# A change to a kernel

A Trainium2 kernel in raw Bass. Each change is traced through the code before it is run; then its result is given, and at the end why.

## The inputs

From the reference program:

~~~python
D_MODEL = 1024
BATCH = 1
SEQ = 512
DEPTH = 2
GRID_W = 64
CTX_LEN = 256
N_MIXERS = 4
EPS = 1e-6
ROPE_THETA = 10000.0
Q_BLOCK = 128
FNET_GROUPS = 8
FNET_GROUP_DIM = D_MODEL // FNET_GROUPS
DIFF_HEAD_DIM = 64
DIFF_HEADS = D_MODEL // (2 * DIFF_HEAD_DIM)
HGRN_EXPAND = 128
HGRN_HEADS = D_MODEL // HGRN_EXPAND
HGRN_HEAD_V = D_MODEL // HGRN_HEADS
HGRN_FORGET_DIM = HGRN_HEADS * HGRN_EXPAND
HGRN_CHUNK = 64
GQA_HEAD_DIM = 128
GQA_Q_HEADS = D_MODEL // GQA_HEAD_DIM
GQA_KV_HEADS = 2
GQA_GROUP = GQA_Q_HEADS // GQA_KV_HEADS
D_FF = -(-8 * D_MODEL // (3 * 256)) * 256
N_FNET_LAYERS = len(range(0, DEPTH, N_MIXERS))
N_DIFF_LAYERS = len(range(1, DEPTH, N_MIXERS))
N_HGRN_LAYERS = len(range(2, DEPTH, N_MIXERS))
N_GQA_LAYERS = len(range(3, DEPTH, N_MIXERS))
DEPTH_2 = 1
N_META = 16
CHUNK = 128
PAD = CHUNK - N_META
D_SSD = 2 * D_MODEL
SSD_HEAD_DIM = 64
H_SSD = D_SSD // SSD_HEAD_DIM
SSD_GROUPS = 4
D_STATE = 128
CONV_K = 4
H_ATT = 16
ATT_HEAD_DIM = 64
def setup_inputs(seed=0):
    out = dict(first_inputs(seed))
    for name, value in second_inputs(seed + 1).items():
        if name != "x":
            out[name + "_2"] = value
    return out
def setup_inputs(seed=0):
    import zlib
    import numpy as np
    out = dict(_drawn_inputs(seed))
    spreads = {}
    factors = {'fnet_b_out': 6.073, 'diff_q_gain': 8.0, 'diff_k_gain': 8.0, 'diff_subln_gain': 4.311}
    for name, (base, spread) in spreads.items():
        noise = np.random.default_rng([zlib.crc32(name.encode()), seed]).standard_normal(out[name].shape)
        drawn = base * np.exp(spread * noise) if base else spread * noise
        out[name] = __import__('jax').numpy.asarray(drawn.astype(out[name].dtype))
    for name, factor in factors.items():
        out[name] = (out[name] * factor).astype(out[name].dtype)
    return out
~~~

## The kernel

This version passes the check below. Parts that the changes do not touch are left out, as marked.

~~~python
from contextlib import ExitStack
import numpy as np
import concourse.bass as bass
from concourse import mybir
F32 = mybir.dt.float32
ALU = mybir.AluOpType
ACT = mybir.ActivationFunctionType
AX = mybir.AxisListType
P = 128
D = 1024
KC = D // P
LAT, CTX, META = 512, 256, 16
NT = LAT // P
ROWS = LAT + CTX
F = 2816
PAIRS = F // 256
GROUPS = [(0, 4), (4, 8), (8, 11)]
HEADS = 8
DH = 64
EPS = 1e-6
LAM_INIT = 0.8 - 0.6 * float(np.exp(-0.3))
SG = 4
COL_Z, COL_X, COL_B, COL_C, COL_DT = 0, 2048, 4096, 4608, 5120
COL_ZA, COL_Q, COL_K, COL_V, COL_F, COL_G = 5152, 6176, 7200, 8224, 9248, 9264
NR = 3
NEG = -1e30
ROW_C, ROW_CC, ROW_NG, ROW_FB, ROW_NP, ROW_SN, ROW_GB, ROW_SUB, ROW_QG, ROW_KG, N_A = 0, 8, 16, 48, 56, 64, 80, 96, 97, 98, 99
ROW_ADA, ROW_CB, N_B = 0, 96, 120
N_C = 96
(K_ID, K_ONE, K_BLK, K_UP, K_LOW, K_NEG, K_DFT, K_COS, K_SIN, N_K) = (0, 128, 256, 384, 512, 640, 768, 1024, 1536, 2048)
def constants():
# ... lines 32 to 43 left out
    col = np.tile(np.arange(64, dtype=np.float32), LAT // 64)
# ... lines 45 to 47 left out
    k[:, K_COS:K_COS + LAT] = np.tile(np.cos(ang), (4, 1))
    k[:, K_SIN:K_SIN + LAT] = np.tile(np.concatenate([-np.sin(ang), np.sin(ang)]), (2, 1))
    def dft(n):
        j = np.arange(n)
        a = 2 * np.pi * (np.outer(j, j) % n) / n
        t = np.stack([np.cos(a), -np.sin(a)], axis=1) / np.sqrt(n * P)
        return np.ascontiguousarray(t.reshape(n // P, P, 2 * n).transpose(1, 0, 2).reshape(P, -1), np.float32)
# ... lines 55 to 79 left out
def ada1_blocks(p):
    return [2 * p, 2 * p + 1] + ([22, 23] if p == PAIRS - 1 else [])
# ... lines 82 to 102 left out
def kernel_body(nc, io, kt_d, dl_d, dc_d, out, dump=None, stage=99):
    PLAN = stream_plan()
    N_OF = {key: n for n, key in enumerate(PLAN)}
    STEPS = step_plan()
    T_OF = {key: t for t, (key, _) in enumerate(STEPS)}
# ... lines 108 to 139 left out
    with ExitStack() as ctx:
        here = [ctx]
        def sb(name, shape, dt=F32):
            return here[-1].enter_context(nc.sbuf_tensor(name, shape, dt))
        def sem(name):
            return ctx.enter_context(nc.semaphore(name))
        bank = [ctx.enter_context(nc.psum_tensor(f"bank{i}", [P, 512], F32)) for i in range(4, 8)]
        two = [ctx.enter_context(nc.psum_tensor(f"two{i}", [P, 1024], F32)) for i in range(2)]
        bank = [two[0][:, 0:512], two[0][:, 512:1024], two[1][:, 0:512], two[1][:, 512:1024]] + [b[:, :] for b in bank]
# ... lines 149 to 165 left out
        lamt = sb("lamt", [P, DH])
        lams = sb("lams", [P, 8])
        gpost = sb("gpost", [P, D])
        ring = sb("ring", [P, NR, KC, 256])
        def phase():
            s = ExitStack()
            here.append(s)
            return s
        def leave():
            here.pop().close()
# ... lines 176 to 182 left out
        rowA, rowB, rowC = sb("rowA", [N_A, P]), sb("rowB", [N_B, P]), sb("rowC", [N_C, P])
        dftL = sb("dftL", [P, NT, 2, LAT])
        dftC = sb("dftC", [P, 2, 2, CTX])
        fa = sb("fa", [P, 2, 6, 256])
# ... lines 187 to 192 left out
        phase()
        kT = sb("kT", [P, HEADS, ROWS])
        qT = sb("qT", [P, HEADS, LAT])
        V = sb("V", [P, 6, D])
        krot = sb("krot", [P, LAT])
        kraw = sb("kraw", [P, LAT])
        prob = sb("prob", [P, 2, 2, ROWS])
        WT = sb("WT", [P, 6, LAT])
# ... lines 201 to 205 left out
        ALL = LAT + META
# ... lines 207 to 221 left out
        BT = sb("BT", [P, 4, ALL])
# ... lines 223 to 245 left out
        PT = sb("PT", [P, 2, 5 * P])
# ... lines 247 to 252 left out
        gsb, gab = sb("gsb", [P, 2, LAT]), sb("gab", [P, 2, LAT])
        orow = sb("orow", [P, 4, D])
        leave()
        leave()
        leave()
        s_load, s_tab, s_x = sem("s_load"), sem("s_tab"), sem("s_x")
        s_x2, s_dft, s_small = sem("s_x2"), sem("s_dft"), sem("s_small")
        ring_ready = [sem(f"ring_ready{i}") for i in range(NR)]
        s_cols_t, s_cols = sem("s_cols_t"), sem("s_cols")
        s_cond, s_xt, s_xlat, s_xctx, s_meta_t, s_meta = sem("s_cond"), sem("s_xt"), sem("s_xlat"), sem("s_xctx"), sem("s_meta_t"), sem("s_meta")
        ada_done, ada_taken, s_mult = sem("ada_done"), sem("ada_taken"), sem("s_mult")
        n_sq, n_used, n_sum, n_ln, n_rstd, h_ready = sem("n_sq"), sem("n_used"), sem("n_sum"), sem("n_ln"), sem("n_rstd"), sem("h_ready")
        tile_done = sem("tile_done")
        f_a, f_acopy, f_y, f_ycopy = sem("f_a"), sem("f_acopy"), sem("f_y"), sem("f_ycopy")
        r_tmp, r_res = sem("r_tmp"), sem("r_res")
        g_silu, g_hid = sem("g_silu"), sem("g_hid")
        v_chain, a_chain = sem("v_chain"), sem("a_chain")
        s_dump = sem("s_dump")
        k_sq, k_sum, k_rstd, k_norm, k_rot, k_done = sem("k_sq"), sem("k_sum"), sem("k_rstd"), sem("k_norm"), sem("k_rot"), sem("k_done")
        v_copy, v_copyd, s_lam, s_lamx = sem("v_copy"), sem("v_copyd"), sem("s_lam"), sem("s_lamx")
        a_s, a_max, a_exp, a_w, a_wt, a_wtc, a_pv, a_sq, a_ms, a_rs, a_o = (sem(x) for x in (
            "a_s", "a_max", "a_exp", "a_w", "a_wt", "a_wtc", "a_pv", "a_sq", "a_ms", "a_rs", "a_o"))
        (c_in, c_acc, c_out, c_t, c_tev, z_act, x_act, x_dve, m_gate, m_mix, o_act) = (sem(x) for x in (
            "c_in", "c_acc", "c_out", "c_t", "c_tev", "z_act", "x_act", "x_dve", "m_gate", "m_mix", "o_act"))
        (d_zero, d_raw, d_biased, d_u, d_w, d_ln, d_expa, d_adt, d_sums, d_dec, d_ct, d_cta) = (sem(x) for x in (
            "d_zero", "d_raw", "d_biased", "d_u", "d_w", "d_ln", "d_expa", "d_adt", "d_sums", "d_dec", "d_ct", "d_cta"))
        (p_lseg, p_xdt, p_xds, p_xd, e_seg, e_exp, e_cb, e_cbm, e_m, e_y, e_yoff, e_st, e_h, e_gated, e_ss, e_rs, e_un, e_t, e_tev) = (sem(x) for x in (
            "p_lseg", "p_xdt", "p_xds", "p_xd", "e_seg", "e_exp", "e_cb", "e_cbm", "e_m", "e_y", "e_yoff", "e_st", "e_h",
            "e_gated", "e_ss", "e_rs", "e_un", "e_t", "e_tev"))
        (b_one, b_k, b_q, b_s, b_max, b_exp, b_pt, b_pta, b_ptd, b_o, b_y, b_yt, b_ytev) = (sem(x) for x in (
            "b_one", "b_k", "b_q", "b_s", "b_max", "b_exp", "b_pt", "b_pta", "b_ptd", "b_o", "b_y", "b_yt", "b_ytev"))
        (o_ss, o_rs, o_xt, o_fin, s_out) = (sem(x) for x in ("o_ss", "o_rs", "o_xt", "o_fin", "s_out"))
        block = ctx.enter_context(nc.Block())
        class Chain:
            def __init__(self, eng, s):
                self.eng, self.s, self.n = eng, s, 0
            def __call__(self, ins):
                self.n += 1
                ins.then_inc(self.s, 1)
            def wait(self):
                self.eng.wait_ge(self.s, self.n)
        def blocks_used(key):
            if key[0] == "ada":
                return ada_done, 24 * key[1] + key[2] + 1
            for t, (_, ends) in enumerate(STEPS):
                if key in ends:
                    return tile_done, 2 * t + 2
            raise KeyError(key)
# ... lines 301 to 332 left out
        def conv_tile(kind, key, j):
            return {"B": 2 * key[1], "C": 4 + 2 * key[1], "xs": 8 + 4 * key[1] + (2 * key[2] if len(key) > 2 else 0)}[kind] + j
        def halves(with_ctx):
            return [(0, LAT, 0), (LAT, ROWS, 1)] if with_ctx else [(0, LAT, 0)]
        NORM_SQ = {0: 0, 1: KC, 2: 2 * KC, 3: 3 * KC, 4: 4 * KC}
        last_stage = stage
        def steps_in(layer, lo, hi):
            return [("in", layer, p, j) for p in range(lo, hi) for j in range(2)]
        @block.sync
        def _(sp):
# ... lines 343 to 345 left out
            def stream(n):
                key = PLAN[n]
                if n >= NR:
                    s, v = blocks_used(PLAN[n - NR])
                    sp.wait_ge(s, v)
                w, r0, kc, c0 = source(key)
                sp.dma_start(ring[:, n % NR, 0:kc, :],
                             w[r0:r0 + kc * P, c0:c0 + 256].rearrange("(c p) n -> p c n", p=P)) \
                    .then_inc(ring_ready[n % NR], 16)
# ... lines 355 to 375 left out
            if stage < 4:
# ... lines 377 to 379 left out
                return
            for i in range(NT):
                sp.wait_ge(o_fin, 2 * i + 2)
                sp.dma_start(out[0, i * P:(i + 1) * P, :], orow[:, i, :]).then_inc(s_out, 16)
            sp.wait_ge(s_out, 16 * NT)
        @block.tensor
        def _(pe):
            used = [0]
            step = [0]
            def weights(key):
                n = used[0]
                assert PLAN[n] == key, (PLAN[n], key)
                used[0] += 1
                pe.wait_ge(ring_ready[n % NR], 16 * (n // NR + 1))
                return ring[:, n % NR]
            def begin(key):
                t = step[0]
                assert STEPS[t][0] == key, (STEPS[t][0], key)
                step[0] += 1
                if t >= 2:
                    for w in banks_read(t - 2):
                        pe.wait_ge(*w)
                return t % 2
            def tile(s, half, parts, extra):
                n = len(parts)
                for i, (w, r, wait) in enumerate(parts):
                    if wait is not None:
                        pe.wait_ge(*wait)
                    m = nc.tensor.matmul(bank[3 * s + half], w, r[:, 0:LAT], start=i == 0, stop=i == n - 1)
                if extra:
                    for i, (w, r, _) in enumerate(parts):
                        m = nc.tensor.matmul(bank[3 * s + 2][:, 256 * half:256 * half + extra], w,
                                             r[:, LAT:LAT + extra], start=i == 0, stop=i == n - 1)
                m.then_inc(tile_done, 1)
            def ada_block(layer, b):
                w = weights(("ada", layer, b))
                i = 24 * layer + b
                if i >= 2:
                    pe.wait_ge(ada_taken, i - 1)
                for j in range(2):
                    for kc in range(KC):
                        m = nc.tensor.matmul(bank[6 + b % 2][:, 2 * j:2 * j + 2], w[:, kc, P * j:P * j + P],
                                             cond[:, kc, :], start=kc == 0, stop=kc == KC - 1)
                m.then_inc(ada_done, 1)
            def norm_sums(i, with_ctx):
                for kc in range(KC):
                    pe.wait_ge(n_sq, NORM_SQ[i] + kc + 1)
                    for a, b, half in halves(with_ctx):
                        m = nc.tensor.matmul(bank[6 + half][:, 0:b - a], ones, sq[:, kc % 2, a:b],
                                             start=kc == 0, stop=kc == KC - 1)
                    m.then_inc(n_used, 1)
# ... lines 431 to 439 left out
            for kc in range(KC):
                if kc >= 2:
                    pe.wait_ge(s_xlat, kc - 1)
                    pe.wait_ge(s_xctx, kc - 1)
                for i in range(NT):
                    nc.tensor.transpose(bank[3 * (kc % 2)][:, i * P:(i + 1) * P], xraw[:, i, kc * P:(kc + 1) * P], ident)
                for i in range(2):
# ... lines 447 to 469 left out
            def dft_rows(g):
# ... lines 471 to 475 left out
                lat, cx = bank[3 + g % 2], bank[5]
                for i in range(NT):
                    for j in range(2):
                        m = nc.tensor.matmul(lat, fa[:, g % 2, i, P * j:P * j + P], dftL[:, i, j, :],
                                             start=i + j == 0, stop=i + j == NT)
                m.then_inc(f_y, 1)
                if g:
# ... lines 483 to 503 left out
            def ffn(layer, first_h):
                extra = CTX if layer == 0 else 0
                for lo, hi in GROUPS:
                    for p in range(lo, hi):
                        wg = weights(("gate", layer, p))
                        wu = weights(("up", layer, p))
                        for j in range(2):
                            s = begin(("in", layer, p, j))
                            for half, w in ((0, wg), (1, wu)):
                                first = p == 0 and j == 0 and half == 0
                                tile(s, half, [(w[:, kc, P * j:P * j + P], hT[:, kc, :],
                                                (h_ready, first_h + kc + 1) if first else None)
# ... lines 516 to 536 left out
            def stat(i, with_ctx):
                pe.wait_ge(k_sq, i + 1)
                if i:
                    pe.wait_ge(k_rstd, i)
                else:
                    pe.wait_ge(n_rstd, 6)
                for a, b, half in halves(with_ctx):
                    m = nc.tensor.matmul(bank[6 + half][:, 0:b - a], blk, sq[:, i % 2, a:b], start=True, stop=True)
                m.then_inc(k_sum, 1)
# ... lines 546 to 564 left out
            for cb in (2, 3):
                for w in banks_read(T_OF[("dv", cb)]):
                    pe.wait_ge(*w)
            pe.wait_ge(k_done, 16)
            pe.wait_ge(k_rstd, 16)
            def scores(u):
                h, i = u // NT, u % NT
                for c in range(2):
                    if u:
                        pe.wait_ge(a_exp, 2 * (u - 1) + c + 1)
                    r = slice(DH * c, DH * c + DH)
                    nc.tensor.matmul(two[c][:, 0:LAT], qT[r, h, i * P:(i + 1) * P], kT[r, h, 0:LAT], start=True, stop=True)
                    nc.tensor.matmul(two[c][:, LAT:ROWS], qT[r, h, i * P:(i + 1) * P], kT[r, h, LAT:ROWS],
                                     start=True, stop=True).then_inc(a_s, 1)
            def turn(u):
                pe.wait_ge(a_w, u + 1)
                for c in range(2):
                    if u:
                        pe.wait_ge(a_wtc, 2 * (u - 1) + c + 1)
                    for i in range(3):
                        m = nc.tensor.transpose(bank[4 + c][:, i * P:(i + 1) * P], prob[:, u % 2, 1, (3 * c + i) * P:(3 * c + i + 1) * P], ident)
                    m.then_inc(a_wt, 1)
            def head_stat(h):
                pe.wait_ge(a_sq, h + 1)
                if h:
                    pe.wait_ge(a_rs, h)
                nc.tensor.matmul(bank[7], ones, sq[:, h % 2, 0:LAT], start=True, stop=True).then_inc(a_ms, 1)
            scores(0)
            for u in range(4 * HEADS):
                if u + 1 < 4 * HEADS:
                    scores(u + 1)
                turn(u)
                h, i = u // NT, u % NT
                if i == 1 and h:
                    head_stat(h - 1)
                if i == NT - 1:
                    pe.wait_ge(a_wtc, 2 * u + 2)
                    if h:
                        pe.wait_ge(a_o, h)
                    for i in range(6):
                        m = nc.tensor.matmul(bank[6], V[:, i, h * P:(h + 1) * P], WT[:, i, :], start=i == 0, stop=i == 5)
                    m.then_inc(a_pv, 1)
            head_stat(HEADS - 1)
            pe.wait_ge(a_exp, 8 * HEADS)
            pe.wait_ge(a_wtc, 8 * HEADS)
            pe.wait_ge(a_o, HEADS)
            for cb in range(4):
                s = begin(("dout", cb))
                w = weights(("dout", cb))
                for j in range(2):
                    tile(s, j, [(w[:, kc, P * j:P * j + P], hT[:, kc, :], None) for kc in range(KC)], 0)
            if stage == 2:
                return
            norm_sums(3, False)
            ffn(1, 3 * KC)
            if stage == 3:
                return
            for kc in range(KC):
                pe.wait_ge(n_sq, NORM_SQ[4] + kc + 1)
                nc.tensor.matmul(bank[6], ones, sqb[:, kc % 2, 0:LAT], start=kc == 0, stop=kc == KC - 1)
                nc.tensor.matmul(bank[7][:, 0:META], ones, sqb[:, kc % 2, LAT:ALL], start=kc == 0, stop=kc == KC - 1) \
                    .then_inc(n_used, 1)
            pe.wait_ge(n_rstd, 9)
# ... lines 628 to 635 left out
            def gemm(key, extra):
                s = begin(key)
                w = weights(key)
                for j in range(2):
                    tile(s, j, [(w[:, kc, P * j:P * j + P], uT[:, kc, :], None) for kc in range(KC)], extra)
            def rows_gemm(key, src, extra):
                s = begin(key)
                w = weights(key)
                for i in range(NT + (extra > 0)):
                    n = P if i < NT else extra
                    for kc in range(KC):
                        m = nc.tensor.matmul(bank[3 * s + i // 2][0:n, 256 * (i % 2):256 * (i % 2) + 256],
                                             src[:, kc, i * P:i * P + n], w[:, kc, :], start=kc == 0, stop=kc == KC - 1)
                m.then_inc(tile_done, 2)
            def b_rows(g):
                pe.wait_ge(c_out, g + 1)
                if g:
                    pe.wait_ge(c_tev, g)
                else:
                    pe.wait_ge(d_cta, 1)
                for i in range(3):
                    nc.tensor.transpose(bank[6][:, i * P:(i + 1) * P], BT[:, g, META + i * P:META + (i + 1) * P], ident)
                nc.tensor.transpose(bank[6][0:META, 3 * P:4 * P], BT[:, g, 0:META], ident).then_inc(c_t, 1)
            gemm(("B", 0), META)
            gemm(("B", 1), META)
            pe.wait_ge(d_adt, 1)
            for i in range(NT):
                nc.tensor.matmul(bank[6][:, 32 * i:32 * i + 32], upper, adt[:, i, :], start=True, stop=True)
            for i in range(3):
# ... lines 665 to 667 left out
            nc.tensor.matmul(bank[6][0:META, 320:352], lower[0:META, 0:META], adt[0:META, 4, :], start=True, stop=True).then_inc(d_sums, 1)
            for i in range(NT):
                c = slice(i * P, (i + 1) * P)
                nc.tensor.matmul(bank[7][0:16, c], logf[0:META, 4, :], ones[0:META, :], start=True, stop=False)
# ... lines 672 to 681 left out
            def ssd(g):
                n0 = 4 * g
                for j in range(4):
                    i = 8 + 4 * g + j
                    pe.wait_ge(c_out, i + 1)
                    pe.wait_ge(c_tev, 4 + 2 * (4 * g + j) if g + j else 4)
                    if g and j == 0:
                        pe.wait_ge(e_tev, 4 * g)
                    for k in range(NT):
                        nc.tensor.transpose(bank[6][:, k * P:(k + 1) * P], cacc[:, i % 2, META + k * P:META + (k + 1) * P], ident)
                    nc.tensor.transpose(bank[7][0:META, 0:P], cacc[:, i % 2, 0:META], ident).then_inc(c_t, 1)
# ... lines 693 to 697 left out
                def segments(i):
                    pe.wait_ge(p_lseg, n0 + i + 1)
                    if i:
                        pe.wait_ge(e_exp, n0 + i)
                    for h in range(8):
                        m = nc.tensor.matmul(two[0][:, h * P:(h + 1) * P], lseg[:, h * P:(h + 1) * P], upper, start=True, stop=True)
                    m.then_inc(e_seg, 1)
                def products(i):
                    if i:
                        pe.wait_ge(e_m, n0 + i)
                    nc.tensor.matmul(bank[2][:, 0:P], BT[:, g, META + i * P:META + (i + 1) * P], CTt[:, g, i * P:(i + 1) * P],
                                     start=True, stop=True).then_inc(e_cb, 1)
                def back(n):
                    pe.wait_ge(e_un, n + 1)
                    if n:
                        pe.wait_ge(e_tev, n)
                    for j in range(4):
                        m = nc.tensor.transpose(bank[6][:, j * P:(j + 1) * P], yrow[:, n % 2, j * P:(j + 1) * P], ident)
                    m.then_inc(e_t, 1)
                segments(0)
                products(0)
                for i in range(NT):
                    n = n0 + i
                    pe.wait_ge(e_h, n + 1)
# ... lines 722 to 749 left out
            def spans(i):
                n = META + (i + 1) * P
                return [(0, min(n, 512))] + ([(512, n)] if n > 512 else [])
            def fox_scores(u):
                f, i, h = u // 16, u // 4 % 4, u % 4
                S = two[u % 2]
                if u >= 2:
                    pe.wait_ge(b_exp, u - 1)
                n = META + (i + 1) * P
                for a, b in spans(i):
                    nc.tensor.matmul(S[:, a:b], qA[0:DH + 2, h, i * P:(i + 1) * P], kA[0:DH + 2, h, a:b], start=True, stop=False)
                    o = max(a, n - P)
                    m = nc.tensor.matmul(S[:, o:b], ident, negm[:, o - (n - P):b - (n - P)], start=False, stop=True)
                m.then_inc(b_s, 1)
            def fox_turn(u):
                f, i, h = u // 16, u // 4 % 4, u % 4
                pe.wait_ge(b_exp, u + 1)
                if u:
                    pe.wait_ge(b_pta, u)
                    pe.wait_ge(b_ptd, u)
                for j in range(i + 1):
                    nc.tensor.transpose(bank[4][:, j * P:(j + 1) * P], probA[:, u % 2, META + j * P:META + (j + 1) * P], ident)
                nc.tensor.transpose(bank[5][0:META, 0:P], probA[:, u % 2, 0:META], ident).then_inc(b_pt, 1)
            def fox_out(u):
                f, i, h = u // 16, u // 4 % 4, u % 4
                pe.wait_ge(b_pta, u + 1)
                pe.wait_ge(b_ptd, u + 1)
                if h == 0 and u:
                    pe.wait_ge(b_y, u // 4)
                o = bank[7][:, 64 * h:64 * h + 64]
                nc.tensor.matmul(o, PT[0:META, u % 2, 4 * P:5 * P], vA[0:META, 4, 64 * h:64 * h + 64], start=True, stop=False)
                for j in range(i + 1):
                    m = nc.tensor.matmul(o, PT[:, u % 2, j * P:(j + 1) * P], vA[:, j, 64 * h:64 * h + 64], start=False, stop=j == i)
                m.then_inc(b_o, 1)
            def fox_back(v):
                pe.wait_ge(b_y, v + 1)
                if v:
                    pe.wait_ge(b_ytev, v)
                for j in range(2):
                    m = nc.tensor.transpose(bank[6][:, j * P:(j + 1) * P], yA[:, j * P:(j + 1) * P], ident)
                m.then_inc(b_yt, 1)
            for f in range(4):
# ... lines 792 to 804 left out
                for u in range(16 * f, 16 * f + 16):
# ... lines 806 to 808 left out
                    if u > 16 * f:
                        fox_out(u - 1)
                    if u % 4 == 1 and u > 16 * f + 1:
                        fox_back(u // 4 - 1)
                fox_out(16 * f + 15)
# ... lines 814 to 831 left out
            for cb in range(4):
                rows_gemm(("wo", cb), mg, 0)
            for i in range(2 * NT):
                if i >= 2:
                    pe.wait_ge(o_fin, i - 1)
# ... lines 837 to 841 left out
        def _(act):
            link = Chain(act, a_chain)
            def rows(dst, a, n, src):
                act.dma_start(dst[a:a + n, :], src).then_inc(s_tab, 16)
# ... lines 846 to 877 left out
            def norm(i, with_ctx, ready=None):
# ... lines 879 to 887 left out
                for a, b, half in halves(with_ctx):
                    link(nc.scalar.activation(rstd[:, a:b], bank[6 + half][:, 0:b - a], ACT.Ln, bias=epsc[:], scale=1.0 / D))
                    link.wait()
                    nc.scalar.activation(rstd[:, a:b], rstd[:, a:b], ACT.Exp, scale=-0.5).then_inc(n_rstd, 1)
            act.wait_ge(s_xlat, KC)
            act.wait_ge(s_xctx, KC)
# ... lines 894 to 950 left out
            def finish(i):
# ... lines 952 to 955 left out
                for a, b, half in halves(with_ctx):
                    link(nc.scalar.activation(rstd[:, a:b], bank[6 + half][:, 0:b - a], ACT.Ln, bias=epsc[:], scale=1.0 / DH))
                    link.wait()
                    m = nc.scalar.activation(rstd[:, a:b], rstd[:, a:b], ACT.Exp, scale=-0.5)
                    if with_ctx and half == 0:
                        link(m)
                m.then_inc(k_rstd, 1)
                act.wait_ge(k_norm, i + 1)
                if i:
                    act.wait_ge(k_done, i)
                for q in range(4):
                    o = 32 * (q ^ 1)
# ... lines 968 to 977 left out
            for cb in range(4):
                t = T_OF[("dv", cb)]
                act.wait_ge(tile_done, 2 * t + 2)
                nc.scalar.activation(V[:, 2:4, 256 * cb:256 * cb + 256], bank[3 * (t % 2) + 1].rearrange("p (a n) -> p a n", a=2), ACT.Copy) \
                    .then_inc(v_copy, 1)
            def weights_of(u):
                for c in range(2):
                    act.wait_ge(a_max, 2 * u + c + 1)
                    if u >= 2:
                        act.wait_ge(a_wt, 2 * (u - 1))
                    nc.scalar.activation(prob[:, u % 2, c, :], two[c][:, 0:ROWS], ACT.Exp, bias=attmx[:, u % 2, c, 1:2],
                                         scale=DH ** -0.5, accum_out=attmx[:, u % 2, c, 2:3]).then_inc(a_exp, 1)
            def head_end(h):
                act.wait_ge(a_pv, h + 1)
                nc.scalar.activation(sq[:, h % 2, 0:LAT], bank[6], ACT.Square).then_inc(a_sq, 1)
                act.wait_ge(a_ms, h + 1)
                if h:
                    act.wait_ge(a_o, h)
                link(nc.scalar.activation(rstd[:, 0:LAT], bank[7], ACT.Ln, bias=epsc[:], scale=1.0 / P))
                link.wait()
                nc.scalar.activation(rstd[:, 0:LAT], rstd[:, 0:LAT], ACT.Exp, scale=-0.5).then_inc(a_rs, 1)
            act.wait_ge(s_lam, 1)
            nc.scalar.activation(lams[:, 2:4], lams[:, 4:6], ACT.Exp).then_inc(s_lamx, 1)
            act.wait_ge(k_done, 16)
            weights_of(0)
            for u in range(4 * HEADS):
                if u + 1 < 4 * HEADS:
                    weights_of(u + 1)
                h, i = u // NT, u % NT
                act.wait_ge(a_wt, 2 * u + 1)
                if i == 0 and h:
                    act.wait_ge(a_pv, h)
                nc.scalar.activation(WT[:, 0:3, i * P:(i + 1) * P], bank[4][:, 0:3 * P].rearrange("p (a n) -> p a n", a=3), ACT.Copy) \
                    .then_inc(a_wtc, 1)
                if i == 1 and h:
                    head_end(h - 1)
            head_end(HEADS - 1)
            if stage == 2:
                return
            norm(3, False, lambda kc: (r_res, 32 + kc + 1))
            ffn(1)
            if stage == 3:
                return
            for kc in range(KC):
                act.wait_ge(r_res, 56 + kc + 1)
                k = NORM_SQ[4] + kc
                act.wait_ge(n_used, k - 1)
                link(nc.scalar.activation(sqb[:, kc % 2, 0:LAT], xT[:, kc, 0:LAT], ACT.Square))
                nc.scalar.activation(sqb[:, kc % 2, LAT:ALL], metaT[:, kc, :], ACT.Square).then_inc(n_sq, 1)
            act.wait_ge(n_used, NORM_SQ[4] + KC)
            for a, b, half in ((0, LAT, 0), (LAT, ALL, 1)):
                link(nc.scalar.activation(rstdb[:, a:b], bank[6 + half][:, 0:b - a], ACT.Ln, bias=epsc[:], scale=1.0 / D))
                link.wait()
                nc.scalar.activation(rstdb[:, a:b], rstdb[:, a:b], ACT.Exp, scale=-0.5).then_inc(n_rstd, 1)
            nc.scalar.activation(expa[:], alog[:], ACT.Exp).then_inc(d_expa, 1)
            act.wait_ge(d_biased, 1)
            nc.scalar.activation(dtu, dta, ACT.Exp, scale=-1.0).then_inc(d_u, 1)
            act.wait_ge(d_w, 1)
            nc.scalar.activation(dtl, dtw, ACT.Ln).then_inc(d_ln, 1)
            def conv_in(kind, key):
                t = T_OF[key]
                act.wait_ge(tile_done, 2 * t + 2)
                for j in range(2):
                    i = conv_tile(kind, key, j)
                    if i >= 2:
                        act.wait_ge(c_acc, i - 1)
                    else:
                        act.wait_ge(d_zero, 1)
                    link(nc.scalar.activation(cin[:, i % 2, 3:3 + META], bank[3 * (t % 2) + 2][:, 256 * j:256 * j + META], ACT.Copy))
                    nc.scalar.activation(cin[:, i % 2, 3 + META:3 + ALL], bank[3 * (t % 2) + j], ACT.Copy).then_inc(c_in, 1)
# ... lines 1048 to 1060 left out
            def conv(kind, key):
                conv_in(kind, key)
                conv_out(kind, key)
            conv("B", ("B", 0))
            act.wait_ge(d_sums, 1)
            link(nc.scalar.activation(dec[:, 0:320], bank[6][:, 0:320], ACT.Exp))
            nc.scalar.activation(dec[0:META, 320:352], bank[6][0:META, 320:352], ACT.Exp).then_inc(d_dec, 1)
            act.wait_ge(d_ct, 1)
            link(nc.scalar.activation(ckT[:, META:ALL], bank[7][0:16, :], ACT.Copy, scale=-8.0))
# ... lines 1070 to 1074 left out
            for g in range(SG):
                for j in range(2):
                    t = T_OF[("z", g, j)]
                    act.wait_ge(tile_done, 2 * t + 2)
                    if g and j == 0:
                        act.wait_ge(e_gated, 4 * g)
                    for i in range(2):
# ... lines 1082 to 1092 left out
                def decay_exp(i):
                    n = 4 * g + i
                    act.wait_ge(e_seg, n + 1)
                    if n >= 2:
                        act.wait_ge(e_y, n - 1)
                    nc.scalar.activation(Mt[:, i % 2].rearrange("p a n -> p (a n)"), two[0][:, :], ACT.Exp).then_inc(e_exp, 1)
                decay_exp(0)
                for i in range(NT):
                    n = 4 * g + i
                    if i + 1 < NT:
                        decay_exp(i + 1)
                    act.wait_ge(e_gated, n + 1)
# ... lines 1105 to 1107 left out
                    link.wait()
                    link(nc.scalar.activation(stt4[:, 2:3], stt4[:, 1:2], ACT.Exp, scale=-0.5))
                    link.wait()
                    nc.scalar.activation(yrow[:, i % 2, :], yrow[:, i % 2, :], ACT.Copy, scale=stt4[:, 2:3]).then_inc(e_un, 1)
            for f in range(4):
# ... lines 1113 to 1132 left out
                def fox_exp(u):
                    i, h = u // 4 % 4, u % 4
                    n = META + (i + 1) * P
                    act.wait_ge(b_max, u + 1)
                    if u >= 2:
                        act.wait_ge(b_pt, u - 1)
                    if h == 0 and u >= 16:
                        act.wait_ge(b_y, u // 4 - 3)
                    nc.scalar.activation(probA[:, u % 2, 0:n], two[u % 2][:, 0:n], ACT.Exp, bias=amx[:, u % 2, 1:2],
                                         scale=DH ** -0.5, accum_out=asum[:, i, h:h + 1]).then_inc(b_exp, 1)
                fox_exp(16 * f)
# ... lines 1144 to 1174 left out
            link.wait()
            nc.scalar.activation(stt4[:, 4:8], stt4[:, 4:8], ACT.Exp, scale=-0.5).then_inc(o_rs, 1)
        @block.vector
        def _(dve):
# ... lines 1179 to 1183 left out
            def take_ada(layer, b):
                dve.wait_ge(ada_done, 24 * layer + b + 1)
                o = 48 * layer + 2 * b
                nc.vector.tensor_tensor(ada[layer][:, 2 * b:2 * b + 2, :],
                                        bank[6 + b % 2][:, 0:4].rearrange("p (a n) -> p a n", a=2),
                                        colB[:, o:o + 2].unsqueeze(2).broadcast_to([P, 2, 2]), ALU.add).then_inc(ada_taken, 1)
            def multipliers(i):
                layer, w = i // 2, i % 2
                dve.wait_ge(ada_taken, 24 * layer + 12 * w + 8)
                nc.vector.scalar_tensor_tensor(out=mult[:, i], in0=ada[layer][:, 24 * w + 8:24 * w + 16, :], scalar=1.0,
                                               in1=colA[:, ROW_NG + 8 * i:ROW_NG + 8 * i + 8].unsqueeze(2).broadcast_to([P, KC, 2]),
                                               op0=ALU.add, op1=ALU.mult).then_inc(s_mult, 1)
                dve.wait_ge(s_mult, i + 1)
            def modulated(i, with_ctx):
                layer, w = i // 2, i % 2
                end = ROWS if with_ctx else LAT
                dve.wait_ge(n_rstd, {0: 2, 1: 4, 2: 6, 3: 7}[i])
                for kc in range(KC):
                    link(nc.vector.tensor_tensor(hT[:, kc, 0:end], xT[:, kc, 0:end], rstd[:, 0:end], ALU.mult))
                    if kc:
                        scale_shift(i, kc - 1, with_ctx)
                scale_shift(i, KC - 1, with_ctx)
            def scale_shift(i, kc, with_ctx):
                layer, w = i // 2, i % 2
                link.wait()
                for a, b, half in halves(with_ctx):
                    m = nc.vector.tensor_scalar(hT[:, kc, a:b], hT[:, kc, a:b], mult[:, i, kc, half:half + 1],
                                                ada[layer][:, 24 * w + kc, half:half + 1], ALU.mult, ALU.add)
                m.then_inc(h_ready, 1)
# ... lines 1213 to 1242 left out
            def residual(t, layer, piece, cb, with_ctx):
                s = t % 2
                dve.wait_ge(tile_done, 2 * t + 2)
                for j in range(2):
                    m = 2 * cb + j
                    for a, b, half in halves(with_ctx):
                        src = bank[3 * s + 2][:, 256 * j:256 * j + 256] if half else bank[3 * s + j]
                        i = nc.vector.scalar_tensor_tensor(out=xT[:, m, a:b], in0=src, scalar=ada[layer][:, 8 * piece + m, half:half + 1],
                                                           in1=xT[:, m, a:b], op0=ALU.mult, op1=ALU.add)
                        if with_ctx and not half:
                            link(i)
                    i.then_inc(r_res, 1)
# ... lines 1255 to 1283 left out
            def normed(i):
# ... lines 1285 to 1301 left out
                link.wait()
                nc.vector.tensor_tensor(dst[:, h, 0:LAT], dst[:, h, 0:LAT], krot[:], ALU.add).then_inc(k_done, 1)
            for i in range(16):
                normed(i)
# ... lines 1306 to 1312 left out
            for j in range(2):
                link(nc.vector.tensor_tensor_reduce(lamt[:], lamv[:, 2 * j * DH:(2 * j + 1) * DH], lamv[:, (2 * j + 1) * DH:(2 * j + 2) * DH],
                                                    1.0, 0.0, ALU.mult, ALU.add, lams[:, j:j + 1]))
                link.wait()
            nc.vector.tensor_copy(lams[:, 4:6], lams[:, 0:2]).then_inc(s_lam, 1)
            dve.wait_ge(s_lamx, 1)
            link(nc.vector.tensor_tensor(lams[:, 0:1], lams[:, 3:4], lams[:, 2:3], ALU.subtract))
            link.wait()
            link(nc.vector.tensor_scalar(lams[:, 6:7], lams[:, 0:1], -LAM_INIT, None, ALU.add))
            link(nc.vector.tensor_scalar(lamt[:, 0:1], colA[:, ROW_SUB:ROW_SUB + 1], 1.0 - LAM_INIT, None, ALU.mult))
            def combine(u):
                dve.wait_ge(a_exp, 2 * u + 2)
                m = attmx[:, u % 2]
                link(nc.vector.reciprocal(m[:, :, 3:4], m[:, :, 2:3]))
                link.wait()
                link(nc.vector.tensor_scalar(m[:, 1, 3:4], m[:, 1, 3:4], lams[:, 6:7], None, ALU.mult))
                link(nc.vector.tensor_scalar(prob[:, u % 2, 0, :], prob[:, u % 2, 0, :], m[:, 0, 3:4], None, ALU.mult))
                link.wait()
                nc.vector.scalar_tensor_tensor(out=prob[:, u % 2, 1, :], in0=prob[:, u % 2, 1, :], scalar=m[:, 1, 3:4],
                                               in1=prob[:, u % 2, 0, :], op0=ALU.mult, op1=ALU.add).then_inc(a_w, 1)
            def maxima(u):
                for c in range(2):
                    dve.wait_ge(a_s, 2 * u + c + 1)
                    m = attmx[:, u % 2, c]
                    link(nc.vector.tensor_reduce(m[:, 0:1], two[c][:, 0:ROWS], AX.X, ALU.max))
                    link.wait()
                    nc.vector.tensor_scalar(m[:, 1:2], m[:, 0:1], -DH ** -0.5, None, ALU.mult).then_inc(a_max, 1)
            def head_out(h):
                dve.wait_ge(a_rs, h + 1)
                nc.vector.scalar_tensor_tensor(out=hT[:, h, 0:LAT], in0=bank[6], scalar=lamt[:, 0:1], in1=rstd[:, 0:LAT],
                                               op0=ALU.mult, op1=ALU.mult).then_inc(a_o, 1)
            maxima(0)
            for u in range(4 * HEADS):
                if u + 1 < 4 * HEADS:
                    maxima(u + 1)
                combine(u)
                h, i = u // NT, u % NT
                dve.wait_ge(a_wt, 2 * u + 2)
                dve.wait_ge(a_wtc, 2 * u + 1)
                if i == 0 and h:
                    dve.wait_ge(a_pv, h)
                nc.vector.tensor_copy(WT[:, 3:6, i * P:(i + 1) * P], bank[5][:, 0:3 * P].rearrange("p (a n) -> p a n", a=3)).then_inc(a_wtc, 1)
                if i == 2 and h:
                    head_out(h - 1)
            head_out(HEADS - 1)
            for cb in range(4):
                residual(T_OF[("dout", cb)], 1, 2, cb, False)
            if stage == 2:
                return
            modulated(3, False)
            ffn(1)
            if stage == 3:
                return
            dve.wait_ge(n_rstd, 9)
            for kc in range(KC):
                gain = colA[:, ROW_NP + kc:ROW_NP + kc + 1]
                link(nc.vector.scalar_tensor_tensor(out=uT[:, kc, 0:LAT], in0=xT[:, kc, 0:LAT], scalar=gain, in1=rstdb[:, 0:LAT],
                                               op0=ALU.mult, op1=ALU.mult))
                nc.vector.scalar_tensor_tensor(out=uT[:, kc, LAT:ALL], in0=metaT[:, kc, :], scalar=gain, in1=rstdb[:, LAT:ALL],
                                               op0=ALU.mult, op1=ALU.mult).then_inc(h_ready, 1)
            dve.wait_ge(d_raw, 1)
            dve.wait_ge(d_zero, 2)
            link(nc.vector.tensor_tensor(dtr[:, 0:4, :], bank[6][:, 0:192].rearrange("p (a n) -> p a n", a=4),
# ... lines 1376 to 1421 left out
            def wide(x, n, k):
                return x.unsqueeze(2).broadcast_to([n, 8, k])
            def heads(x):
                return x.rearrange("p (h d) -> p h d", h=8)
            for g in range(SG):
# ... lines 1427 to 1438 left out
                def keep(n):
                    dve.wait_ge(e_t, n + 1)
                    c = ROW_SN + 4 * (n // 4)
                    nc.vector.tensor_tensor(ysT[:, 4 * (n // 4):4 * (n // 4) + 4, (n % 4) * P:(n % 4 + 1) * P],
                                            bank[6].rearrange("p (a n) -> p a n", a=4),
                                            colA[:, c:c + 4].unsqueeze(2).broadcast_to([P, 4, P]), ALU.mult).then_inc(e_tev, 1)
                for i in range(NT):
                    n = 4 * g + i
                    y = yrow[:, i % 2, :]
# ... lines 1448 to 1478 left out
            for f in range(4):
# ... lines 1480 to 1503 left out
                def fox_max(u):
                    i = u // 4 % 4
                    dve.wait_ge(b_s, u + 1)
                    link(nc.vector.tensor_reduce(amx[:, u % 2, 0:1], two[u % 2][:, 0:META + (i + 1) * P], AX.X, ALU.max))
                    link.wait()
                    if u >= 2:
                        dve.wait_ge(b_exp, u - 1)
                    nc.vector.tensor_scalar(amx[:, u % 2, 1:2], amx[:, u % 2, 0:1], -DH ** -0.5, None, ALU.mult).then_inc(b_max, 1)
# ... lines 1512 to 1524 left out
                def fox_keep(v):
                    i = v % 4
                    dve.wait_ge(b_yt, v + 1)
                    nc.vector.tensor_copy(yaT[:, 2 * f:2 * f + 2, i * P:(i + 1) * P], bank[6][:, 0:256].rearrange("p (a n) -> p a n", a=2)) \
                        .then_inc(b_ytev, 1)
                fox_max(16 * f)
                for u in range(16 * f, 16 * f + 16):
# ... lines 1532 to 1537 left out
                    nc.vector.tensor_copy(PT[0:META, u % 2, 4 * P:5 * P], bank[5][0:META, 0:P]).then_inc(b_ptd, 1)
                    if h == 0 and u > 16 * f:
                        fox_gate(u // 4 - 1)
                    if h == 2 and u > 16 * f + 2:
                        fox_keep(u // 4 - 1)
                fox_gate(4 * f + 3)
# ... lines 1544 to 1562 left out
            dve.wait_ge(tile_done, 2 * T_OF[("wo", 3)] + 2)
            for i in range(NT):
                nc.vector.tensor_tensor_reduce(junk[:, D * i:D * i + D], orow[:, i, :], orow[:, i, :], 1.0, 0.0, ALU.mult, ALU.add, stt4[:, i:i + 1]) \
                    .then_inc(o_ss, 1)
            dve.wait_ge(o_rs, 1)
            for i in range(NT):
                link(nc.vector.scalar_tensor_tensor(out=orow[:, i, :], in0=orow[:, i, :], scalar=stt4[:, 4 + i:5 + i], in1=gpost[:],
                                               op0=ALU.mult, op1=ALU.mult))
# ... lines 1571 to 1576 left out
        def _(pool):
# ... lines 1578 to 1582 left out
            def wide(x, n, k):
                return x.unsqueeze(2).broadcast_to([n, 8, k])
            def heads(x):
                return x.rearrange("p (h d) -> p h d", h=8)
            pool.wait_ge(d_dec, 1)
            for g in range(SG):
                hs = slice(8 * g, 8 * g + 8)
                def decays(i):
                    n = 4 * g + i
                    if n:
                        pool.wait_ge(e_seg, n)
                    else:
                        pool.wait_ge(d_adt, 1)
                    nc.gpsimd.tensor_tensor(lseg[:, 0:8 * P].rearrange("p (h s) -> p h s", h=8), wide(adt[:, i, hs], P, P),
                                            lower.unsqueeze(1).broadcast_to([P, 8, P]), ALU.mult).then_inc(p_lseg, 1)
# ... lines 1598 to 1605 left out
                nc.gpsimd.tensor_tensor(heads(xds[0:META, :]), heads(xdt[0:META, 0, :]), wide(dec[0:META, 320 + 8 * g:328 + 8 * g], META, 64), ALU.mult) \
                    .then_inc(p_xds, 1)
                for i in range(NT):
                    n = 4 * g + i
                    if i >= 2:
# ... lines 1611 to 1635 left out
INPUTS = ['x', 'c', 'ctx', 'c_ctx', 'w_ada', 'b_ada', 'norm_gain', 'ffn_w_in', 'ffn_w_out', 'fnet_w_out', 'fnet_b_out',
# ... lines 1637 to 1639 left out
STAGE = 99
def kernel(**inputs):
# ... lines 1642 to 1645 left out
    for name in INPUTS:
        a = np.ascontiguousarray(inputs[name])
        arrays[f"in_{name}"] = a
        io[name] = nc.dram_tensor(f"in_{name}", a.shape, F32, kind="ExternalInput").ap()
    tables = []
    for name, a in zip(("table", "dft_lat", "dft_ctx"), constants()):
        arrays[name] = a
        tables.append(nc.dram_tensor(name, a.shape, F32, kind="ExternalInput").ap())
    out = nc.dram_tensor("out_0", (1, LAT, D), F32, kind="ExternalOutput").ap()
    dump = nc.dram_tensor("dump", (P, KC * ROWS), F32, kind="ExternalOutput").ap() if STAGE < 99 else None
# ... lines 1656 to 1659 left out
~~~

## The check

Each version is built for the chip and then run in the instruction-level simulator with its race detector on. The run must end, and the outputs must be finite and agree with the reference within bounds. A version can fail by a data race, a semaphore race, a deadlock, NaN or inf, wrong values, a read of memory that it has not written, or a refusal by the build. The simulator fills memory that was never written with NaN and refuses most reads of bytes that still belong to an earlier tile.

## Change 1, to the kernel above

~~~diff
--- before.py
+++ after.py
@@ -589,10 +589,7 @@
                 if h:
                     pe.wait_ge(a_rs, h)
                 nc.tensor.matmul(bank[7], ones, sq[:, h % 2, 0:LAT], start=True, stop=True).then_inc(a_ms, 1)
-            scores(0)
-            for u in range(4 * HEADS):
-                if u + 1 < 4 * HEADS:
-                    scores(u + 1)
+            def after(u):
                 turn(u)
                 h, i = u // NT, u % NT
                 if i == 1 and h:
@@ -604,6 +601,13 @@
                     for i in range(6):
                         m = nc.tensor.matmul(bank[6], V[:, i, h * P:(h + 1) * P], WT[:, i, :], start=i == 0, stop=i == 5)
                     m.then_inc(a_pv, 1)
+            scores(0)
+            for u in range(4 * HEADS):
+                if u + 1 < 4 * HEADS:
+                    scores(u + 1)
+                if u:
+                    after(u - 1)
+            after(4 * HEADS - 1)
             head_stat(HEADS - 1)
             pe.wait_ge(a_exp, 8 * HEADS)
             pe.wait_ge(a_wtc, 8 * HEADS)
@@ -996,13 +1000,7 @@
                 link(nc.scalar.activation(rstd[:, 0:LAT], bank[7], ACT.Ln, bias=epsc[:], scale=1.0 / P))
                 link.wait()
                 nc.scalar.activation(rstd[:, 0:LAT], rstd[:, 0:LAT], ACT.Exp, scale=-0.5).then_inc(a_rs, 1)
-            act.wait_ge(s_lam, 1)
-            nc.scalar.activation(lams[:, 2:4], lams[:, 4:6], ACT.Exp).then_inc(s_lamx, 1)
-            act.wait_ge(k_done, 16)
-            weights_of(0)
-            for u in range(4 * HEADS):
-                if u + 1 < 4 * HEADS:
-                    weights_of(u + 1)
+            def keep_turned(u):
                 h, i = u // NT, u % NT
                 act.wait_ge(a_wt, 2 * u + 1)
                 if i == 0 and h:
@@ -1011,6 +1009,16 @@
                     .then_inc(a_wtc, 1)
                 if i == 1 and h:
                     head_end(h - 1)
+            act.wait_ge(s_lam, 1)
+            nc.scalar.activation(lams[:, 2:4], lams[:, 4:6], ACT.Exp).then_inc(s_lamx, 1)
+            act.wait_ge(k_done, 16)
+            weights_of(0)
+            for u in range(4 * HEADS):
+                if u + 1 < 4 * HEADS:
+                    weights_of(u + 1)
+                if u:
+                    keep_turned(u - 1)
+            keep_turned(4 * HEADS - 1)
             head_end(HEADS - 1)
             if stage == 2:
                 return
@@ -1341,11 +1349,7 @@
                 dve.wait_ge(a_rs, h + 1)
                 nc.vector.scalar_tensor_tensor(out=hT[:, h, 0:LAT], in0=bank[6], scalar=lamt[:, 0:1], in1=rstd[:, 0:LAT],
                                                op0=ALU.mult, op1=ALU.mult).then_inc(a_o, 1)
-            maxima(0)
-            for u in range(4 * HEADS):
-                if u + 1 < 4 * HEADS:
-                    maxima(u + 1)
-                combine(u)
+            def keep_turned(u):
                 h, i = u // NT, u % NT
                 dve.wait_ge(a_wt, 2 * u + 2)
                 dve.wait_ge(a_wtc, 2 * u + 1)
@@ -1354,6 +1358,14 @@
                 nc.vector.tensor_copy(WT[:, 3:6, i * P:(i + 1) * P], bank[5][:, 0:3 * P].rearrange("p (a n) -> p a n", a=3)).then_inc(a_wtc, 1)
                 if i == 2 and h:
                     head_out(h - 1)
+            maxima(0)
+            for u in range(4 * HEADS):
+                if u + 1 < 4 * HEADS:
+                    maxima(u + 1)
+                combine(u)
+                if u:
+                    keep_turned(u - 1)
+            keep_turned(4 * HEADS - 1)
             head_out(HEADS - 1)
             for cb in range(4):
                 residual(T_OF[("dout", cb)], 1, 2, cb, False)
~~~

### Trace

1. The hunks, in order.
 - PE: the loop body becomes `after(u)` (`turn`, `head_stat`, the PV matmul). It runs as `after(u - 1)` behind `scores(u + 1)`, with `after(31)` at the end. Touched, among others: banks 4 to 7, `prob`, `WT`, `a_w`, `a_wt`, `a_wtc`, `a_pv`.
 - ACT, two hunks: the copy of `bank[4]` to `WT[:, 0:3]` and `head_end` become `keep_turned(u)`, one trip late.
 - DVE, two hunks: the copy of `bank[5]` to `WT[:, 3:6]` and `head_out` become `keep_turned(u)`, behind `combine(u + 1)`. `maxima` and `combine` keep their trips.
 No shape, buffer or wait value changes.

2. Can the first trips block?
 - PE runs scores 0, 1, 2, after 0, scores 3, after 1. `scores(2)` needs `a_exp` 3 and 4, from `weights_of(1)`, which needs no `a_wt`.
 - `weights_of(2)` needs `a_wt` 2, from `turn(0)`, which stands behind `scores(2)` only and needs `a_w` 1 from `combine(0)`.
 - `scores(3)` needs `a_exp` 5 and 6, and `turn(0)` already precedes it on PE. These trips proceed.

3. Are two `prob` slots still enough? `weights_of(u)` waits `a_wt` at 2*(u-1), which is `turn(u-2)` complete. So exp 2 overwrites slot 0 after turn 0, and exp 31 slot 1 after turn 29 (`a_wt` 60). `combine(u)` waits for `a_exp` 2u+2. `attmx` slot u%2 is rewritten by `maxima(u+2)` only after `combine(u)` in DVE order, as before. Closed by those lines.

4. Can a head boundary block? `after(3)` needs `a_wtc` 8, both copies of u=3. ACT reaches its copy after `weights_of(5)`, whose `scores(5)` stands before `after(3)` on PE. DVE reaches its copy after `combine(4)`. Then `a_pv` 1 releases `keep_turned(4)`. `head_stat(0)` in `after(5)` needs `a_sq` 1 from `head_end(0)`, which needs `a_wt` 11 from the turn just before. `a_o` 1 comes from DVE `keep_turned(6)`, needed at `after(7)`. No cycle found.

5. `a_wtc` has two incrementers, ACT (to 2u+1) and DVE (to 2u+2). DVE's copy u follows ACT's through `dve.wait_ge(a_wtc, 2 * u + 1)`. What puts ACT's copy u after DVE's copy u-1? Of `a_wtc`, `turn(u)` c=0 asks only 2(u-1)+1, met by ACT's own increment, and ACT's copy u, except at the first trip of a later head (`i == 0 and h`), where it also waits `a_pv`, asks only `a_wt` 2u+1, that c=0 turn.
 - Before the change, `turn(u)` waited `a_w` u+1 from `combine(u)`, which stood behind DVE's copy u-1. That supplied the order.
 - Now `combine(u)` stands before `keep_turned(u - 1)`, so `a_w` no longer supplies it.

6. Does `a_max` replace it? ACT `keep_turned(u)` stands behind `weights_of(u+2)`, which waits for `maxima(u+2)` in DVE trip u+1. DVE `keep_turned(u-1)` is in trip u, earlier. For u=1: exp 3, maxima 3 in trip 2, copy 0 in trip 1; ordered. For u=15: maxima 17 in trip 16, copy 14 in trip 15; ordered. For u=29: maxima 31 in trip 30, copy 28 in trip 29; ordered.

7. The last trips: in ACT trip 31 there is no `weights_of(32)`. `keep_turned(30)` has behind it only `weights_of(31)`, hence maxima 31, which opens DVE trip 30; DVE's copy 29 closes that trip.
 - `turn(30)` c=0 needs `a_w` 31 (`combine(30)`, before copy 29) and `a_wtc` 59 (ACT's copy 29). ACT copy 30 then needs `a_wt` 61.
 - `head_end(6)` lies between on ACT, but its `a_pv` 7, `a_ms` 7 and `a_o` 6 come from u=27, PE's `head_stat(6)` and DVE's copy trip 26. None comes after DVE's copy 29.
 - So ACT's increment for u=30 and DVE's for u=29 are unordered. `turn(30)` c=1, waiting `a_wtc` 60, can be met by either.
 - The same holds at u=31: c=1 waits 62, which DVE's copy 30 or ACT's copy 31 can supply, since `combine(31)` precedes DVE's copy 30.

8. Consequence: if the wrong increment meets the wait, PE transposes into `bank[5]` while DVE still reads it. The PSUM page forbids a TensorE write and a VectorE read in one bank and quadrant together. This depends on timing; the unordered increments are there on every schedule.

9. The remaining places are quiet: the final `a_wtc` 64 wait covers all copies, and `bank[6]` stays guarded by `a_o`. Ranking: the ambiguous `a_wtc` wait at u=30 comes first, and the `bank[5]` overlap is its possible effect. The forecast is a semaphore race on `a_wtc`.

Verdict before the run: it fails with a semaphore race (chance of passing: 9 in 100).

### Result

The version failed with a semaphore race.

~~~text
SemaphoreRace: Activation (I-9198) increments semaphore 153:a_wtc from 60 to 61 and is not ordered after PE (I-3970)'s wait for it >= 60, which can be met by DVE (I-11431) (incremented it to 60) and also by this update: on hardware the wait may pass after either.
~~~

## Trying a fix

Step 7 found this fault: PE's wait for `a_wtc` >= 60 is `turn(30)` at `c=1`, DVE's update to 60 is its copy 29, and Activation's 60 to 61 is its copy 30. ACT's copy `u` needs a direct wait for DVE's copy `u-1`.

~~~diff
--- before.py
+++ after.py
@@ -1004,4 +1004,6 @@
                 h, i = u // NT, u % NT
                 act.wait_ge(a_wt, 2 * u + 1)
+                if u:
+                    act.wait_ge(a_wtc, 2 * u)
                 if i == 0 and h:
                     act.wait_ge(a_pv, h)
~~~

ACT's copy `u` now follows count 2u, and DVE's copy `u` already follows 2u+1, so the increments form one sequence, at `u=31` too. The risk is a cycle: DVE's copy `u-1` needs exponentials up to `u`, `turn(u-1)`, ACT's copy `u-1` and earlier head work, all issued before ACT reaches the new wait. A hidden second fault is the larger remaining doubt, and it looks small. Chance of passing: 92 in 100.

The patched version passed the check.

The run confirms that, with the added wait, no race is reported and no trip blocks; the patched version was not run on a chip. The patch cures the fault, at `u=31` as well. It gives up ACT's freedom to run copies 30 and 31 ahead of DVE's copies 29 and 30; elsewhere `a_max` gave that order already. "needs a direct wait" is too strong: `turn(u)` at `c=0` waiting for 2u would order them too.

## Why change 1 failed

An update that can also meet a wait must be ordered after that wait, or after the updates that the wait counted. The message states the first half. Before the change, `a_w` from `combine(u)`, behind DVE's copy u-1, gave the order.

A chip can be harmed, depending on timing: PE would transpose into `bank[5]` while DVE reads it, by the Trainium skill's PSUM page a `PSUM_COLLISION` with wrong data.

The trace in hindsight. The forecast was right. Steps 5 to 7 decided it, and they hold: `a_w` had lost its place as the order, `a_max` supplied it while `weights_of(u + 2)` existed, and the last trips had neither. The message names the pair that step 7 found. The result does not show the `bank[5]` overlap of step 8 occurring; it remains a timing possibility. In the patched version ACT's copy u waits for DVE's copy u-1, so a wait for 2u at c=1 passes only after that copy has left the bank. The second pair, at u=31, was not reached by the message, but the code gave the same disorder, and the same added wait closes it. No deciding step rested on left-out lines.

To carry over. When a software pipeline is shifted by a trip and two engines increment one semaphore, check what orders their increments in the last trips too, where a look-ahead step that ordered them no longer runs.
